# A change to a kernel

A Trainium2 kernel in Tile. Each change is traced through the code before it is run; then its result is given, and at the end why.

## The inputs

From the reference program:

~~~python
D_MODEL = 2048
BATCH = 1
SEQ = 256
DEPTH = 1
CHUNK = 64
N_HEADS_M = 4
HEAD_DIM_M = 256
D_M = N_HEADS_M * HEAD_DIM_M
N_HEADS_SB = 8
HEAD_DIM_SB = 128
D_SB = N_HEADS_SB * HEAD_DIM_SB
CONV_W = 4
D_FF = 5632
D_PLE = 256
Q_BLOCK = 128
ALPHA = (2.0 * DEPTH) ** 0.25
BETA = (8.0 * DEPTH) ** -0.25
LN_EPS = 1e-5
NEG_BIG = -1e30
F_BIAS_LO = 3.0
F_BIAS_HI = 6.0
IN_COLS = 4 * D_M + 2 * N_HEADS_M + 3 * D_SB + 2 * D_MODEL
kernel_name = "hybrid_mlstm_stickbreaking_macaron_deepnorm"
_drawn_inputs = setup_inputs
def setup_inputs(seed: int = 0) -> dict:
    key = jax.random.key(seed)
    ks = jax.random.split(key, 24)
    f32 = jnp.float32
    def nrm(k, shape, scale):
        return jax.random.normal(k, shape, f32) * scale
    col_scale = jnp.concatenate([
        jnp.ones((2 * D_M,), f32), jnp.full((D_M,), BETA, f32),
        jnp.ones((D_M + 2 * N_HEADS_M + 2 * D_SB,), f32), jnp.full((D_SB,), BETA, f32),
        jnp.ones((2 * D_MODEL,), f32)])
    f_bias = jnp.linspace(F_BIAS_LO, F_BIAS_HI, N_HEADS_M, dtype=f32)
    b_gates_m = jnp.concatenate([nrm(ks[5], (DEPTH, N_HEADS_M), 0.1),
                                 f_bias[None, :] + nrm(ks[6], (DEPTH, N_HEADS_M), 0.1)], axis=-1)
    return {
        "x": nrm(ks[0], (BATCH, SEQ, D_MODEL), 1.0),
        "p": nrm(ks[1], (DEPTH, BATCH, SEQ, D_PLE), 1.0),
        "ffn1_w1": nrm(ks[2], (DEPTH, D_MODEL, D_FF), D_MODEL ** -0.5),
        "ffn1_w3": nrm(ks[3], (DEPTH, D_MODEL, D_FF), D_MODEL ** -0.5),
        "ffn1_w2": nrm(ks[4], (DEPTH, D_FF, D_MODEL), BETA * D_FF ** -0.5),
        "ln1_g": 1.0 + nrm(ks[7], (DEPTH, D_MODEL), 0.02),
        "ln1_b": nrm(ks[8], (DEPTH, D_MODEL), 0.02),
        "w_in": nrm(ks[9], (DEPTH, D_MODEL, IN_COLS), D_MODEL ** -0.5) * col_scale,
        "b_gates_m": b_gates_m,
        "conv_m": nrm(ks[10], (DEPTH, CONV_W, 2 * D_M), CONV_W ** -0.5),
        "norm_m": 1.0 + nrm(ks[11], (DEPTH, D_M), 0.02),
        "w_up_m": nrm(ks[12], (DEPTH, D_M, D_MODEL), BETA * D_M ** -0.5),
        "w_up_sb": nrm(ks[13], (DEPTH, D_SB, D_MODEL), BETA * D_SB ** -0.5),
        "w_out": nrm(ks[14], (DEPTH, D_MODEL, D_MODEL), BETA * D_MODEL ** -0.5),
        "ln2_g": 1.0 + nrm(ks[15], (DEPTH, D_MODEL), 0.02),
        "ln2_b": nrm(ks[16], (DEPTH, D_MODEL), 0.02),
        "ffn2_w1": nrm(ks[17], (DEPTH, D_MODEL, D_FF), D_MODEL ** -0.5),
        "ffn2_w3": nrm(ks[18], (DEPTH, D_MODEL, D_FF), D_MODEL ** -0.5),
        "ffn2_w2": nrm(ks[19], (DEPTH, D_FF, D_MODEL), BETA * D_FF ** -0.5),
        "ln3_g": 1.0 + nrm(ks[20], (DEPTH, D_MODEL), 0.02),
        "ln3_b": nrm(ks[21], (DEPTH, D_MODEL), 0.02),
        "w_ple_gate": nrm(ks[22], (DEPTH, D_MODEL, D_MODEL), D_MODEL ** -0.5),
        "w_ple_proj": nrm(ks[23], (DEPTH, D_PLE, D_MODEL), D_PLE ** -0.5),
    }
def setup_inputs(seed=0):
    import zlib
    import numpy as np
    out = dict(_drawn_inputs(seed))
    spreads = {}
    factors = {'ln1_g': 3.088,
     'ln1_b': 2.885,
     'norm_m': 8.0,
     'ln2_g': 3.022,
     'ln2_b': 3.196,
     'ln3_g': 3.201,
     'ln3_b': 3.073}
    for name, (base, spread) in spreads.items():
        noise = np.random.default_rng([zlib.crc32(name.encode()), seed]).standard_normal(out[name].shape)
        drawn = base * np.exp(spread * noise) if base else spread * noise
        out[name] = jnp.asarray(drawn.astype(out[name].dtype))
    for name, factor in factors.items():
        out[name] = (out[name] * factor).astype(out[name].dtype)
    return out
~~~

## The kernel

This version passes the check below. Parts that the changes do not touch are left out, as marked.

~~~python
import heapq
from contextlib import ExitStack
import concourse.bass as bass
import concourse.tile as tile
from concourse import mybir
from concourse._compat import with_exitstack
F32 = mybir.dt.float32
F32R = mybir.dt.float32r
ACT = mybir.ActivationFunctionType
ALU = mybir.AluOpType
P = 128
S = 256
TT = S // P
D = 2048
FF = 5632
HM, DM = 4, 256
HS, DS = 8, 128
PLE = 256
ALPHA = 2.0 ** 0.25
EPS = 1e-5
COL = 512
PAGES = 44
TEMP_BUFS = 6
FORMED = 8
SPARE = 2
RAW_FFN, RAW_MIX, RAW_EDGE = 16, 5, 4
SPLIT_FFN, SPLIT_MIX, SPLIT_EDGE = 5, 6, 11
EDGE = 6
PSUM_BUFS = 6
SKEW = 6
WARM2 = 2
TURN_GAP = 3.4
DELAY = {
    "after": 14.0, "form": 14.0, "ln_turn": 5.0, "ln_step": 1.7, "h": 8.0, "silu": 6.0, "late": 9.0, "rest": 1.2, "mt": 3.2,
    "sbt": 4.6, "g0": 3.0, "g1": 4.0, "g2": 12.0, "cv0": 1.0, "cv1": 3.5, "cv2": 1.3,
    "m0": 3.0, "m1": 0.6, "m2": 0.6, "m3": 4.6, "m4": 4.6, "s0": 6.6, "s1": 6.7, "s2": 5.0,
}
class Sched:
    def __init__(self):
        self.now = 0.0
        self.heap = []
        self.count = 0
        self.slots = []
    def spawn(self, gen, delay=0.0):
        self.count += 1
        heapq.heappush(self.heap, (self.now + delay, self.count, gen))
    def spaced(self, gen, delay, gap):
        due = self.now + delay
        for t in sorted(self.slots):
            if abs(t - due) < gap - 1e-9:
                due = t + gap
        self.slots = [t for t in self.slots if t > self.now - gap] + [due]
        self.spawn(gen, due - self.now)
    def step(self):
        due, _, gen = heapq.heappop(self.heap)
        try:
            delay = next(gen)
        except StopIteration:
            return
        self.count += 1
        heapq.heappush(self.heap, (max(due, self.now) + delay, self.count, gen))
    def run(self):
        while self.heap and self.heap[0][0] <= self.now + 1e-9:
            self.step()
    def until(self, ready):
        while not ready():
            assert self.heap, "nothing left to run"
            self.step()
class ActT:
    def __init__(self, alloc, forms=None):
        self.alloc = alloc
        self.forms, self.whole = forms, {}
        self.tiles = {}
        self.left = {}
        self.users = {}
    def get(self, c, tt):
        if (c, tt) not in self.tiles:
            self.tiles[c, tt] = self.alloc()
            self.left[c, tt] = 4
        return self.tiles[c, tt]
    def mark(self, c, tt, n):
        self.left[c, tt] -= n
    def planned(self, c, tt):
        self.users[c, tt] = self.users.get((c, tt), 0) + 1
    def used(self, c, tt):
        self.users[c, tt] -= 1
        return self.users[c, tt] == 0
    def ready(self, c, tt):
        return self.left.get((c, tt)) == 0
class Raw:
    def __init__(self, src, cols, plus=None):
        self.src, self.cols, self.plus, self.tile = src, cols, plus, None
class Weight:
    def __init__(self, raw, loads, frees, make=None, after=None):
        self.raw, self.loads, self.frees, self.make, self.after = raw, loads, frees, make, after
        self.cols, self.uses, self.index, self.made = raw.cols, 0, None, False
        self.then = None
class Unit:
    def __init__(self, tile, tt, acc, act, chunk, sub, start, stop, done):
        self.tile, self.cols, self.tt, self.acc = tile, tile.cols, tt, acc
        self.act, self.chunk, self.sub = act, chunk, sub
        self.start, self.stop, self.done = start, stop, done
        self.onto = False
        tile.uses += 1
        act.planned(chunk, tt)
class Boundary:
    def __init__(self, mixer):
        self.mixer = mixer
def weave(main, side):
    n = sum(isinstance(u, Unit) for u in main)
    out, at, seen = [], 0, 0
    for u in main:
        out.append(u)
        if isinstance(u, Unit):
            seen += 1
            while at < len(side) and at * n < seen * len(side):
                if side[at] is not None:
                    out.append(side[at])
                at += 1
    return out
def flat(pairs):
    return [u for p in pairs for u in p]
def skewed(pairs):
    return [p[0] for p in pairs] + [p[1] for p in pairs]
# ... lines 125 to 131 left out
):
# ... lines 133 to 136 left out
    consts = ctx.enter_context(tc.tile_pool(name="consts", bufs=1))
    res_pool = ctx.enter_context(tc.tile_pool(name="res", bufs=1))
    page_pool = ctx.enter_context(tc.tile_pool(name="page", bufs=PAGES))
    temp_pool = ctx.enter_context(tc.tile_pool(name="temp", bufs=TEMP_BUFS))
    small = ctx.enter_context(tc.tile_pool(name="small", bufs=4))
    ps_pool = ctx.enter_context(tc.tile_pool(name="ps", bufs=PSUM_BUFS, space=bass.MemoryType.PSUM))
    seed_pool = ctx.enter_context(tc.tile_pool(name="seed", bufs=1, space=bass.MemoryType.PSUM))
    ctx.enter_context(tc.manual_schedule())
    seeded = [seed_pool.tile([P, COL], F32, name=f"seeded{k}") for k in range(2)]
    sched = Sched()
    temps = [0]
    def temp():
        sched.until(lambda: temps[0] < TEMP_BUFS)
        temps[0] += 1
        return temp_pool.tile([P, COL], F32, name="temp", tag="temp")
    def drop(n=1):
        temps[0] -= n
    def misc(shape):
        return ps_pool.tile(shape, F32, name="ms", tag="ps")
    def big(shape=(P, 1024)):
        return page_pool.tile(list(shape), F32, name="big", tag="page")
    pages = [0]
    def act_tile():
        pages[0] += 1
        return page_pool.tile([P, 2, 4, P], F32R, name="actT", tag="page")
    tables = {ACT.Silu: "silu_and_others", ACT.Sigmoid: "sigmoid_and_others", ACT.Sqrt: "sqrt_and_others",
              ACT.Exp: "natural_log_exp_and_others", ACT.Ln: "natural_log_exp_and_others"}
    table = [None]
    def use_table(func):
        if func in tables and tables[func] != table[0]:
            table[0] = tables[func]
            nc.scalar.preload_act_table_set(table[0])
    def activate(out, in_, func, **kw):
        use_table(func)
        nc.scalar.activation(out, in_, func, **kw)
    ones = consts.tile([P, P], F32, name="ones")
    nc.vector.memset(ones[:], 1.0)
    ident = consts.tile([P, P], F32, name="ident")
    nc.gpsimd.affine_select(ident[:], ones[:], pattern=[[-1, P]], compare_op=ALU.is_equal,
                            fill=0.0, base=0, channel_multiplier=1)
    eps = consts.tile([P, 1], F32, name="eps")
    nc.vector.memset(eps[:], EPS)
    xres = [res_pool.tile([P, D], F32, name=f"xres{t}") for t in range(TT)]
    def load_x(c, t):
        cs = slice(c * COL, (c + 1) * COL)
        nc.sync.dma_start(out=xres[t][:, cs], in_=x[t * P:(t + 1) * P, cs])
    tri = consts.tile([P, P], F32, name="tri")
    nc.gpsimd.affine_select(tri[:], ones[:], pattern=[[-1, P]], compare_op=ALU.is_ge,
                            fill=0.0, base=0, channel_multiplier=1)
    def split_psum(hi, lo, ps):
        nc.scalar.copy(hi, ps)
        nc.vector.tensor_tensor(out=lo, in0=ps, in1=hi, op=ALU.subtract)
    def transposed(src, act, c, t):
        ps = misc([P, 4, P])
        for k in range(4):
            nc.tensor.transpose(ps[:, k], src[:, k * P:(k + 1) * P], ident[:])
        dst = act.get(c, t)
        nc.scalar.copy(dst[:, 0], ps[:])
        if act.forms:
            if c not in act.whole:
                act.whole[c] = big()
                pages[0] += 1
            nc.scalar.copy(act.whole[c][:, t * COL:(t + 1) * COL], ps.rearrange("q k s -> q (k s)"))
        nc.vector.tensor_tensor(out=dst[:, 1], in0=ps[:], in1=dst[:, 0], op=ALU.subtract)
        act.mark(c, t, 4)
        if act.forms and all(act.ready(c, h) for h in range(TT)):
            sched.spawn(form_turn(act, c), DELAY["form"] + 3.0 * c)
    def form_turn(act, c):
        a = [act.whole[c][:, t * COL:(t + 1) * COL] for t in range(TT)]
        s12, s34 = temp(), temp()
        l, r = slice(0, 2 * P), slice(2 * P, 4 * P)
        nc.vector.tensor_tensor(out=s12[:, l], in0=a[1][:, l], in1=a[1][:, r], op=ALU.subtract)
        nc.vector.tensor_tensor(out=s12[:, r], in0=s12[:, l], in1=a[0][:, l], op=ALU.subtract)
        nc.vector.tensor_tensor(out=s34[:, l], in0=a[0][:, l], in1=a[1][:, l], op=ALU.subtract)
        nc.vector.scalar_tensor_tensor(out=s34[:, r], in0=a[0][:, r], scalar=-1.0, in1=s12[:, r],
                                       op0=ALU.mult, op1=ALU.subtract)
        yield 4.0
        pages[0] -= 1
        for h, src in enumerate((s12, s34)):
            dst = act.forms.get(c, h)
            split_psum(dst[:, 0], dst[:, 1], src.rearrange("q (k s) -> q k s", s=P))
            drop()
            act.forms.mark(c, h, 4)
    def rows_of(w, r, col0, cols):
        return Raw(w[r:r + 2 * P, col0:col0 + cols].rearrange("(k p) c -> p k c", p=P), cols)
    def plain(raw):
        return Weight(raw, [raw], [raw])
    def group(w, rows, col0, cols, act, done):
        accs = [{} for _ in range(TT)]
        pairs = []
        for i, r in enumerate(rows):
            tile = plain(rows_of(w, r, col0, cols))
            pairs.append([Unit(tile, t, accs[t], act, r // COL, r % COL // P,
                               i == 0, i == len(rows) - 1, done) for t in range(TT)])
        return pairs
    def seven(wa, wb, rows, col0, cols, act, done):
        n = rows // (4 * P)
        banks = {k: {} for k in "XEBW"}
        def unit(m, i, tile, src, half, sub, bank, first):
            u = Unit(tile, half, banks[bank], src, i, sub, first and i == 0, i == n - 1,
                     lambda ps, t, m=m: done(m, banks))
            u.onto = not first
            return u
        def quarter(w, i, sub):
            return rows_of(w, (4 * i + sub) * P, col0, cols)
        def grow(raw, src):
            def load():
                nc.gpsimd.dma_start(out=raw.tile[:, :, :cols], in_=src.src, accum_op=ALU.add)
            return load
        def plus(a, b):
            def make():
                nc.vector.tensor_tensor(out=a.tile[:, :, :cols], in0=a.tile[:, :, :cols], in1=b.tile[:, :, :cols],
                                        op=ALU.add)
            return make
        one, five, six, two, four, rest = [], [], [], [], [], []
        for i in range(n):
            t, b21 = quarter(wa, i, 0), quarter(wa, i, 2)
# ... lines 254 to 256 left out
            one.append(unit(1, i, w1, act, 0, 0, "X", True))
            five.append(unit(5, i, w5, act.forms, 0, 0, "E", True))
            six.append(unit(6, i, w6, act.forms, 0, 2, "B", False))
            two.append(unit(2, i, Weight(b21, [b21], []), act, 0, 2, "X", False))
            four.append(unit(4, i, Weight(t, [], [t, b21], plus(t, b21)), act, 1, 2, "E", False))
            b12, b22 = quarter(wb, i, 0), quarter(wb, i, 2)
            rest.append(unit(7, i, Weight(b12, [b12, b22], [b12], plus(b12, b22)), act.forms, 1, 0, "W", False))
            rest.append(unit(3, i, Weight(b22, [], [b22]), act.forms, 1, 2, "B", False))
        return one, five, six, two, four, rest
    def chained(parts):
        out = list(parts[0][0]) + [None] * FORMED
        for j, (_, five, six, two, four, rest) in enumerate(parts):
            ahead = list(parts[j + 1][0]) if j + 1 < len(parts) else []
            n = len(five)
            out += five + [None] * 3 + six + two[:1]
            for i in range(n):
                out += two[i + 1:i + 2] + four[i:i + 1] + (ahead[i - 2:i - 1] if i >= 2 else [])
            ahead = ahead[n - 2:]
            for i, u in enumerate(rest):
                out += [u] + ahead[i:i + 1]
        return out
    program = []
    def boundary(mixer):
        program.append(Boundary(mixer))
    class Norm:
        def __init__(self, g, b, act, after):
            self.g_in, self.b_in, self.act, self.after = g, b, act, after
            self.stats, self.half = {}, {}
        def load(self):
            use_table(ACT.Sqrt)
            self.g, self.b = [big(), big()], [big(), big()]
            for k in range(2):
                ks = slice(k * 1024, (k + 1) * 1024)
                nc.sync.dma_start(out=self.g[k][:], in_=self.g_in[ks].partition_broadcast(P))
                nc.sync.dma_start(out=self.b[k][:], in_=self.b_in[ks].partition_broadcast(P))
        def chunk(self, t, c):
            if t not in self.stats:
                self.stats[t] = small.tile([P, 4, 6], F32, name="stats", tag="stats")
            nc.vector.bn_stats(out=self.stats[t][:, c], in_=xres[t][:, c * COL:(c + 1) * COL])
            if c == 3:
                sched.spawn(self.finish(t))
        def finish(self, t):
            mv = small.tile([P, 2], F32, name="mv", tag="mv")
            nc.vector.bn_aggr(out=mv[:], in_=self.stats[t][:])
            rstd = small.tile([P, 1], F32, name="rstd", tag="rstd")
            activate(rstd[:], mv[:, 1:2], ACT.Sqrt, bias=eps[:, 0:1])
            nc.vector.reciprocal(out=rstd[:], in_=rstd[:])
            for c in range(4):
                xs = xres[t][:, c * COL:(c + 1) * COL]
                gs = slice((c % 2) * COL, (c % 2 + 1) * COL)
                nc.vector.tensor_scalar(out=xs, in0=xs, scalar1=mv[:, 0:1], scalar2=rstd[:, 0:1],
                                        op0=ALU.subtract, op1=ALU.mult)
                nc.vector.tensor_tensor(out=xs, in0=xs, in1=self.g[c // 2][:, gs], op=ALU.mult)
                nc.vector.tensor_tensor(out=xs, in0=xs, in1=self.b[c // 2][:, gs], op=ALU.add)
                sched.spawn(self.turn(t, c), DELAY["ln_turn"])
                yield DELAY["ln_step"]
        def turn(self, t, c):
            xs = xres[t][:, c * COL:(c + 1) * COL]
            transposed(xs, self.act, c, t)
            if self.after:
                yield DELAY["after"]
                self.after(xs)
            return
            yield
    def scaled(xs):
        nc.gpsimd.tensor_scalar(out=xs, in0=xs, scalar1=ALPHA, scalar2=None, op0=ALU.mult)
    def ffn(w1, w3, w2, act, norm, skew=True, ahead=()):
        n = FF // COL
        hT = ActT(act_tile)
        def turn(src, c, t):
            transposed(src, hT, c, t)
            drop()
            return
            yield
        def up(c):
            s = {}
            def gate(ps, t):
                s[t] = temp()
                activate(s[t][:], ps, ACT.Silu)
            def hidden(ps, t):
                nc.vector.tensor_tensor(out=s[t][:], in0=ps, in1=s[t][:], op=ALU.mult)
                sched.spaced(turn(s[t], c, t), DELAY["h"] + 2.0 * t, TURN_GAP)
            return group(w1, range(0, D, 2 * P), c * COL, COL, act, gate), group(w3, range(0, D, 2 * P), c * COL, COL, act, hidden)
        def up7(c):
            s = {}
            def both(out, a, b, op):
                nc.vector.tensor_tensor(out=out, in0=a, in1=b, op=op)
            def done(m, banks):
                ps = {k: v["ps"][:] for k, v in banks.items() if v}
                if m == 5:
                    e = temp()
                    nc.scalar.copy(e[:], ps["E"])
                    banks["B"]["ps"], banks["W"]["ps"] = seeded
                    both(banks["B"]["ps"][:], ps["X"], e[:], ALU.subtract)
                    drop()
                elif m == 6:
                    nc.scalar.copy(banks["W"]["ps"][:], ps["B"])
                elif m == 4:
                    s[1] = temp()
                    nc.scalar.copy(s[1][:], ps["E"])
                elif m == 2:
                    s[0] = temp()
                    sched.spawn(silu(s[0], ps["X"]), DELAY["silu"])
                elif m == 7:
                    both(s[1][:], ps["W"], s[1][:], ALU.add)
                    sched.spawn(silu(s[1], s[1][:]), DELAY["silu"])
                elif m == 3:
                    nc.vector.scalar_tensor_tensor(out=s[0][:], in0=ps["B"], scalar=-1.0, in1=s[0][:],
                                                   op0=ALU.mult, op1=ALU.mult)
                    sched.spaced(turn(s[0], c, 0), DELAY["h"], TURN_GAP)
                    sched.spawn(late(ps["W"]), DELAY["late"])
            def silu(out, src):
                activate(out[:], src, ACT.Silu)
                return
                yield
            def late(w):
                nc.vector.scalar_tensor_tensor(out=s[1][:], in0=w, scalar=-1.0, in1=s[1][:],
                                               op0=ALU.mult, op1=ALU.mult)
                sched.spaced(turn(s[1], c, 1), DELAY["h"], TURN_GAP)
                return
                yield
            return seven(w1, w3, D, c * COL, COL, act, done)
        def down(*chunks):
            pairs = []
            for g in range(D // COL):
                def add(ps, t, g=g):
                    xs = xres[t][:, g * COL:(g + 1) * COL]
                    nc.vector.scalar_tensor_tensor(out=xs, in0=ps, scalar=0.5, in1=xs,
                                                   op0=ALU.mult, op1=ALU.add)
                    if n - 1 in chunks:
                        norm.chunk(t, g)
                pairs += group(w2, [c * COL + r for c in chunks for r in (0, 2 * P)], g * COL, COL, hT, add)
            return pairs
        gate, hidden = zip(*(up(c) for c in (0, 5, 8)))
        program.extend((skewed(gate[0][:SKEW]) if skew else flat(gate[0][:SKEW])) + flat(gate[0][SKEW:]))
        rest, tail = down(9), down(10)
        main = flat(hidden[0] + gate[1] + down(0) + hidden[1] + down(1) + down(2) + down(5) + down(3) + gate[2] + down(4)
                    + hidden[2] + down(6) + down(7, 8))
        program.extend(main[:8] + weave(main[8:], chained([up7(c) for c in (1, 2, 3, 4, 6, 7, 9, 10)])))
        program.append(norm.load)
        program.extend(ahead)
        program.extend(flat(rest) + flat(tail[:-SKEW]) + skewed(tail[-SKEW:]))
        boundary(True)
    xT = ActT(act_tile, ActT(act_tile))
    def start(c, t):
        xs = xres[t][:, c * COL:(c + 1) * COL]
        transposed(xs, xT, c, t)
        scaled(xs)
        return
        yield
    x1T = ActT(act_tile)
    norm1 = Norm(ln1_g[0], ln1_b[0], x1T, None)
    ffn(ffn1_w1[0], ffn1_w3[0], ffn1_w2[0], xT, norm1, skew=False, ahead=[lambda: mixer_setup()])
    st = {}
    flags = set()
    def mixer_setup():
        st["sel"] = big()[0:HM, 0:HM * P].rearrange("q (h s) -> q h s", s=P)
        nc.vector.memset(st["sel"], 1.0)
        nc.gpsimd.affine_select(st["sel"], st["sel"], pattern=[[-1, HM], [0, P]], compare_op=ALU.is_equal,
                                fill=0.0, base=0, channel_multiplier=1)
        raw = temp()
        nc.sync.dma_start(out=raw[0:64, 0:P], in_=conv_m[0].rearrange("j (b q) -> (j b) q", q=P))
        st["cw"] = small.tile([P, 64], F32, name="cw", bufs=1)
        st["bi"] = small.tile([HM, 1], F32, name="bi", bufs=1)
        st["bf"] = small.tile([HM, 1], F32, name="bf", bufs=1)
        bg = b_gates_m[0].rearrange("(a h) -> a h", h=HM)
        nc.sync.dma_start(out=st["bi"][:], in_=bg[0].rearrange("(h o) -> h o", o=1))
        nc.sync.dma_start(out=st["bf"][:], in_=bg[1].rearrange("(h o) -> h o", o=1))
        def later():
            yield 12.0
            ps = misc([P, 64])
            nc.tensor.transpose(ps[:], raw[0:64, 0:P], ident[0:64, 0:64])
            nc.vector.tensor_copy(out=st["cw"][:], in_=ps[:])
            drop()
            flags.add("cw")
        sched.spawn(later())
    def wait(*names):
        while not all(f in flags for f in names):
            yield 0.6
    sq0 = 2 * DM * HM + 2 * DM * HM + 2 * HM
    def sb_columns(ps, t, first, count):
        for which in range(3):
            lo, hi = max(first, 8 * which), min(first + count, 8 * which + 8)
            if lo >= hi:
                continue
            name = ("sq", "sk", "sv")[which]
            src = ps[:, (lo - first) * DS:(hi - first) * DS]
            if which == 2:
                if (name, t) not in st:
                    st[name, t] = big()
                cs = slice((lo - 16) * DS, (hi - 16) * DS)
                nc.scalar.copy(st[name, t][:, cs], src)
                flags.update((name, t, h - 16) for h in range(lo, hi))
            else:
                stage = temp()
                nc.scalar.copy(stage[:, :(hi - lo) * DS], src)
                sched.spawn(sb_turn(name, t, stage, lo - 8 * which, hi - lo), DELAY["sbt"])
    def sb_turn(name, t, stage, h0, n):
        ps = misc([P, 4, P])
        for k in range(n):
            nc.tensor.transpose(ps[:, k], stage[:, k * P:(k + 1) * P], ident[:])
        a = h0
        while a < h0 + n:
            b = min(h0 + n, (a // 4 + 1) * 4)
            if (name, "T", a // 4) not in st:
                st[name, "T", a // 4] = big().rearrange("q (h s) -> q h s", s=S)
            nc.vector.tensor_copy(out=st[name, "T", a // 4][:, a % 4:a % 4 + b - a, t * P:(t + 1) * P],
# ... lines 464 to 470 left out
    def gates_done(ps, t):
        stage_g[t] = small.tile([P, 2 * HM], F32, name="gst", tag="gst", bufs=2)
        nc.scalar.copy(stage_g[t][:], ps[:, 0:2 * HM])
        sb_columns(ps[:, 2 * HM:], t, 0, 2)
        if t == TT - 1:
            sched.spawn(gates(), DELAY["g0"])
    def gates():
        ps = misc([HM, 2, S])
# ... lines 479 to 481 left out
        rows = big()
# ... lines 483 to 487 left out
        activate(sp, sp, ACT.Exp, scale=-1.0)
        activate(sp, sp, ACT.Ln, bias=ones[0:HM, 0:1])
# ... lines 490 to 499 left out
        ps = misc([P, 2, TT, HM])
# ... lines 501 to 503 left out
        st["a"] = small.tile([P, TT, HM], F32, name="aT", bufs=1)
        st["em"] = small.tile([P, TT, HM], F32, name="em", bufs=1)
# ... lines 506 to 508 left out
    def qk_done(which, g):
        stage = {}
        def done(ps, t):
            stage[t] = temp()
            nc.scalar.copy(stage[t][:], ps)
            if t == TT - 1:
                sched.spawn(conv(which, g, stage), DELAY["cv0"])
        return done
    def conv(which, g, stage):
        yield from wait("cw")
        for e in range(2):
            h = 2 * g + e
# ... lines 521 to 525 left out
            if ("qk", h) not in st:
                st["qk", h] = page_pool.tile([P, 2, 2, S], F32, name="qk", tag="page")
# ... lines 528 to 542 left out
    def v_done(g):
        def done(ps, t):
            st["v", t, g] = big()[:, 0:2 * (DM + 1)].rearrange("q (h d) -> q h d", d=DM + 1)
            nc.vector.memset(st["v", t, g][:, :, DM:], 1.0)
            nc.scalar.copy(st["v", t, g][:, :, 0:DM], ps.rearrange("q (h d) -> q h d", d=DM))
            flags.add(("v", t, g))
        return done
    def load_norm_m():
        st["nm"] = big()
        nc.sync.dma_start(out=st["nm"][:], in_=norm_m[0].partition_broadcast(P))
    def mo_done(g):
        def done(ps, t):
            if ("mo", t) not in st:
                st["mo", t] = big()
            cs = slice(g * COL, (g + 1) * COL)
            activate(st["mo", t][:, cs], ps, ACT.Sigmoid)
            nc.gpsimd.tensor_tensor(out=st["mo", t][:, cs], in0=st["mo", t][:, cs],
                                    in1=st["nm"][:, cs], op=ALU.mult)
            flags.add(("mo", t, g))
        return done
    ymT, ysbT = ActT(act_tile), ActT(act_tile)
    def diag(tl):
        return tl[:, 0:512].rearrange("q (a s) -> q a s", s=S)[:, :, 0:P]
    def mlstm(h):
        yield from wait("gates", ("qk", 0, h), ("qk", 1, h), ("v", 0, h // 2), ("v", 1, h // 2))
        d = temp()
        ps = misc([P, S])
# ... lines 570 to 577 left out
        ps = misc([P, 3 * P])
# ... lines 579 to 585 left out
        mv = small.tile([P, TT, 2], F32, name="hmv", tag="hmv")
        r = small.tile([P, TT], F32, name="hr", tag="hr")
# ... lines 588 to 600 left out
        for t in range(TT):
            stats = small.tile([P, 6], F32, name="hst", tag="hst")
            nc.vector.bn_stats(out=stats[:], in_=hs[:, t])
            nc.vector.bn_aggr(out=mv[:, t], in_=stats[:])
        rstd = small.tile([P, TT, 1], F32, name="hrs", tag="hrs")
        activate(rstd[:], mv[:, :, 1:2], ACT.Sqrt, bias=eps[:, 0:1])
        yield DELAY["m3"]
        yield from wait(("mo", 0, h // 2), ("mo", 1, h // 2))
        nc.vector.reciprocal(out=rstd[:], in_=rstd[:])
        for t in range(TT):
# ... lines 611 to 623 left out
    def stick(h):
        yield from wait(*[(n, t, h) for n in ("sq", "sk", "sv") for t in range(TT)])
        q, k = st["sq", "T", h // 4][:, h % 4], st["sk", "T", h // 4][:, h % 4]
        ps = misc([P, 3 * P])
# ... lines 628 to 640 left out
        ps = misc([P, 3 * P])
# ... lines 642 to 649 left out
        ps = misc([P, S])
# ... lines 651 to 658 left out
    def in_sequence(gens):
        for g in gens:
            yield from g
    head = group(w_in, range(0, D, 2 * P), 0, COL, x1T, qk_done(0, 0))
    program.extend(skewed(head[:SKEW]) + flat(head[SKEW:]))
    program.extend(flat(group(w_in, range(0, D, 2 * P), 4096, 2 * HM + 2 * DS, x1T, gates_done)))
    for which, g in ((0, 1), (1, 0), (1, 1)):
        program.extend(flat(group(w_in, range(0, D, 2 * P), which * 1024 + g * COL, COL, x1T, qk_done(which, g))))
    program.append(load_norm_m)
    program.append(lambda: [sched.spawn(in_sequence([mlstm(a), mlstm(a + 1)])) for a in (0, 2)])
    for g in range(2):
        program.extend(flat(group(w_in, range(0, D, 2 * P), 2048 + g * COL, COL, x1T, v_done(g))))
    for g in range(2):
        program.extend(flat(group(w_in, range(0, D, 2 * P), 3072 + g * COL, COL, x1T, mo_done(g))))
    first = 2
    for n in (4, 4, 4, 4, 4, 2):
        program.extend(flat(group(w_in, range(0, D, 2 * P), sq0 + first * DS, n * DS, x1T,
                                  lambda ps, t, f=first, n=n: sb_columns(ps, t, f, n))))
        first += n
        if first == 18:
            program.append(lambda: [sched.spawn(in_sequence([stick(a), stick(a + 2), stick(a + 4), stick(a + 6)]))
                                    for a in (0, 1)])
    mergedT = ActT(act_tile)
    ga0 = sq0 + 3 * HS * DS
    gt = {}
    def gate_done(g, half):
        def done(ps, t):
            if (g, t) not in gt:
                gt[g, t] = big()
            activate(gt[g, t][:, half * COL:(half + 1) * COL], ps, ACT.Sigmoid)
        return done
    def up_done(g, half):
        def done(ps, t):
            a = gt[g, t][:, half * COL:(half + 1) * COL]
            nc.vector.tensor_tensor(out=a, in0=ps, in1=a, op=ALU.mult)
            if half:
                m = gt[g, t][:, 0:COL]
                nc.vector.tensor_tensor(out=m, in0=m, in1=a, op=ALU.add)
                if g == 3:
                    sched.spawn(merge_turn(g, t), DELAY["mt"])
        return done
    def merge_turn(g, t):
        transposed(gt[g, t], mergedT, g, t)
        return
        yield
    def branch(g, half):
        return flat(group(w_in, range(0, D, 2 * P), ga0 + half * D + g * COL, COL, x1T, gate_done(g, half)))
    def ups(g):
        return (flat(group(w_up_m, range(0, HM * DM, 2 * P), g * COL, COL, ymT, up_done(g, 0)))
                + flat(group(w_up_sb, range(0, HS * DS, 2 * P), g * COL, COL, ysbT, up_done(g, 1))))
    program.extend(branch(0, 0) + branch(0, 1) + branch(1, 0) + branch(1, 1))
    program.extend(ups(0) + ups(1))
    program.extend(branch(2, 0) + branch(2, 1) + ups(2))
    program.extend(branch(3, 0) + branch(3, 1))
    program.append(lambda: [sched.spawn(merge_turn(g, t), 1.0 + 2.0 * g + t) for g in range(3) for t in range(TT)])
    program.extend(ups(3))
    x2T = ActT(act_tile, ActT(act_tile))
    norm2 = Norm(ln2_g[0], ln2_b[0], x2T, scaled)
    def out_done(g):
        def done(ps, t):
            xs = xres[t][:, g * COL:(g + 1) * COL]
            nc.vector.scalar_tensor_tensor(out=xs, in0=xs, scalar=ALPHA, in1=ps, op0=ALU.mult, op1=ALU.add)
            norm2.chunk(t, g)
        return done
    for g in range(4):
        pairs = group(w_out, range(0, D, 2 * P), g * COL, COL, mergedT, out_done(g))
        if g == 3:
            program.extend(flat(pairs[:-SKEW]) + skewed(pairs[-SKEW:]))
        else:
            program.extend(flat(pairs))
        if g == 1:
            program.append(norm2.load)
    boundary(False)
    x3T = ActT(act_tile)
    norm3 = Norm(ln3_g[0], ln3_b[0], x3T, None)
    ffn(ffn2_w1[0], ffn2_w3[0], ffn2_w2[0], x2T, norm3)
    pT = ActT(act_tile)
    proj = {}
    def load_p():
        for t in range(TT):
            raw = temp()
            nc.sync.dma_start(out=raw[:, 0:PLE], in_=p[t * P:(t + 1) * P])
            sched.spawn(turn_p(raw, t), 8.0)
    def turn_p(raw, t):
        ps = misc([P, 2, P])
        for k in range(2):
            nc.tensor.transpose(ps[:, k], raw[:, k * P:(k + 1) * P], ident[:])
        dst = pT.get(0, t)
        split_psum(dst[:, 0, 0:2], dst[:, 1, 0:2], ps[:])
        pT.mark(0, t, 4)
        drop()
        return
        yield
    def proj_done(g):
        def done(ps, t):
            if (g // 2, t) not in proj:
                proj[g // 2, t] = big()
            nc.scalar.copy(proj[g // 2, t][:, (g % 2) * COL:(g % 2 + 1) * COL], ps)
        return done
    def ple_done(c0, n):
        def done(ps, t):
            cs = slice(c0, c0 + n)
            y = temp()[:, :n]
            activate(y, ps, ACT.Sigmoid)
            nc.vector.tensor_tensor(out=y, in0=y, in1=proj[c0 // 1024, t][:, c0 % 1024:c0 % 1024 + n], op=ALU.mult)
            nc.vector.tensor_tensor(out=y, in0=y, in1=xres[t][:, cs], op=ALU.add)
            nc.sync.dma_start(out=out[t * P:(t + 1) * P, cs], in_=y)
            drop()
        return done
    at = len(program) - 24
    program.insert(at, load_p)
    for g in range(4):
        program.extend(flat(group(w_ple_proj[0], range(0, PLE, 2 * P), g * COL, COL, pT, proj_done(g))))
    for c0, n in ((0, COL), (512, COL), (1024, COL), (1536, 256), (1792, 256)):
        program.extend(flat(group(w_ple_gate[0], range(0, D, 2 * P), c0, n, x3T, ple_done(c0, n))))
    def warm(n):
        ps = misc([P, P])
        for _ in range(n):
            nc.tensor.matmul(ps[:], ones[:], ones[:], start=True, stop=True)
    for ps in seeded:
        for k in range(4):
            nc.tensor.matmul(ps[:, k * P:(k + 1) * P], ones[:], ones[:], start=k == 0, stop=k == 3)
    weights, edges = [], []
    for u in program:
        if isinstance(u, Boundary):
            edges.append((len(weights), u.mixer))
        elif isinstance(u, Unit) and u.tile.index is None:
            u.tile.index = len(weights)
            weights.append(u.tile)
    raws = [r for w in weights for r in w.loads]
    splits = {}
    pos = {"load": 0, "split": 0, "at": 0, "raw": 0}
    def mixing():
        j = pos["split"]
        return any(-EDGE <= j - e < EDGE for e, _ in edges) or [m for e, m in edges if e <= j][-1:] == [True]
    def limits(j):
        if any(-EDGE <= j - e < EDGE for e, _ in edges):
            return RAW_EDGE, SPLIT_EDGE
        mixer = [m for e, m in edges if e <= j][-1:] == [True]
        return (RAW_MIX, SPLIT_MIX) if mixer else (RAW_FFN, SPLIT_FFN)
    def pieces(j):
        return [slice(0, 1), slice(1, 2)] if j == 0 else [slice(0, 2)]
    def loads(most=len(raws)):
        while (pos["load"] < most and pos["raw"] < (4 if pos["at"] < 6 else limits(pos["split"])[0])
               and (mixing() or pages[0] + pos["raw"] + 2 * limits(pos["split"])[1] < PAGES - SPARE)):
            j = pos["load"]
            r = raws[j]
            r.tile = page_pool.tile([P, 2, COL], F32, name="raw", tag="page")
            for ks in pieces(j):
                nc.sync.dma_start(out=r.tile[:, ks, :r.cols], in_=r.src[:, ks])
                if j == 0 and ks.start == 0:
                    load_x(0, 1)
            if r.plus is not None:
                nc.gpsimd.dma_start(out=r.tile[:, :, :r.cols], in_=r.plus, accum_op=ALU.add)
            pos["load"] += 1
            pos["raw"] += 1
    def make(j):
        if j >= len(weights):
            return
        w = weights[j]
        if w.after is not None and w.after.index >= pos["split"]:
            return
        if w.make and not w.made and all(r.tile is not None for r in w.loads):
            w.make()
            w.made = True
    def split_one():
        j = pos["split"]
        w = weights[j]
        make(j)
        assert w.made or not w.make
        r = w.raw.tile[:, :, :w.cols]
        splits[j] = [page_pool.tile([P, 2, COL], F32R, name="split", tag="page") for _ in range(2)]
        hi, lo = (h[:, :, :w.cols] for h in splits[j])
        for ks in pieces(j):
            nc.scalar.copy(hi[:, ks], r[:, ks])
            make(j + 1)
            if weights[min(j + 1, len(weights) - 1)].made or not weights[min(j + 1, len(weights) - 1)].make:
                make(j + 2)
            nc.vector.tensor_tensor(out=lo[:, ks], in0=r[:, ks], in1=hi[:, ks], op=ALU.subtract)
        if w.then:
            w.then()
        pos["split"] += 1
        pos["raw"] -= len(w.frees)
        for r in w.frees:
            r.tile = None
        loads()
    def splits_due():
        most = pos["at"] + 3 if pos["at"] < 8 else len(weights)
        while pos["split"] < most and len(splits) < limits(pos["split"])[1]:
            split_one()
    for c in range(4):
        if c == 0:
            load_x(0, 0)
            loads(1)
        for t in range(TT):
            if c:
                load_x(c, t)
# ... lines 856 to 859 left out
    sched.now = 0.02
# ... lines 861 to 863 left out
    for u in program:
# ... lines 865 to 874 left out
        if u.start:
            u.acc["ps"] = ps_pool.tile([P, COL], F32, name="mm", tag="ps")
        ps = u.acc["ps"][:, :u.cols]
# ... lines 878 to 895 left out
_INS = ["x", "p", "ffn1_w1", "ffn1_w3", "ffn1_w2", "ln1_g", "ln1_b", "w_in", "b_gates_m", "conv_m", "norm_m",
        "w_up_m", "w_up_sb", "w_out", "ln2_g", "ln2_b", "ffn2_w1", "ffn2_w3", "ffn2_w2", "ln3_g", "ln3_b",
        "w_ple_gate", "w_ple_proj"]
_OUTS = [((1, S, D), "float32")]
def kernel(**inputs):
# ... lines 901 to 905 left out
    for name in _INS:
        a = np.ascontiguousarray(inputs[name])
        arrays[f"in_{name}_dram"] = a
        args.append(nc.dram_tensor(f"in_{name}_dram", a.shape, mybir.dt.from_np(a.dtype), kind="ExternalInput").ap())
    for i, (shape, dtype) in enumerate(_OUTS):
        dt = mybir.dt.from_np(np.dtype(dtype))
        args.append(nc.dram_tensor(f"out_{i}_dram", shape, dt, kind="ExternalOutput").ap())
# ... lines 913 to 917 left out
~~~

## The check

Each version is built for the chip and then run in the instruction-level simulator with its race detector on. The run must end, and the outputs must be finite and agree with the reference within bounds. A version can fail by a data race, a semaphore race, a deadlock, NaN or inf, wrong values, a read of memory that it has not written, or a refusal by the build. The simulator fills memory that was never written with NaN and refuses most reads of bytes that still belong to an earlier tile. Tile gives a tile its slot at its first write; tiles of one tag take their slots in the order in which the code first writes them, while other ready work may be reordered; a deadlock over slots is found when the kernel is built.

## Change 1, to the kernel above

~~~diff
--- before.py
+++ after.py
@@ -25,13 +25,13 @@
 SPARE = 2
 RAW_FFN, RAW_MIX, RAW_EDGE = 16, 5, 4
 SPLIT_FFN, SPLIT_MIX, SPLIT_EDGE = 5, 6, 11
-EDGE = 6
+EDGE = 8
 PSUM_BUFS = 6
-SKEW = 6
+SKEW = 8
 WARM2 = 2
 TURN_GAP = 3.4
 DELAY = {
-    "after": 14.0, "form": 14.0, "ln_turn": 5.0, "ln_step": 1.7, "h": 8.0, "silu": 6.0, "late": 9.0, "rest": 1.2, "mt": 3.2,
+    "gb": 12.0, "form": 14.0, "ln_turn": 3.4, "ln_step": 0.7, "h": 8.0, "silu": 6.0, "late": 9.0, "rest": 1.2, "mt": 3.2,
     "sbt": 4.6, "g0": 3.0, "g1": 4.0, "g2": 12.0, "cv0": 1.0, "cv1": 3.5, "cv2": 1.3,
     "m0": 3.0, "m1": 0.6, "m2": 0.6, "m3": 4.6, "m4": 4.6, "s0": 6.6, "s1": 6.7, "s2": 5.0,
 }
@@ -193,11 +193,15 @@
         dst = act.get(c, t)
         nc.scalar.copy(dst[:, 0], ps[:])
         if act.forms:
-            if c not in act.whole:
-                act.whole[c] = big()
-                pages[0] += 1
-            nc.scalar.copy(act.whole[c][:, t * COL:(t + 1) * COL], ps.rearrange("q k s -> q (k s)"))
+            nc.scalar.copy(whole(act, c, t), ps.rearrange("q k s -> q (k s)"))
         nc.vector.tensor_tensor(out=dst[:, 1], in0=ps[:], in1=dst[:, 0], op=ALU.subtract)
+        finished(act, c, t)
+    def whole(act, c, t):
+        if c not in act.whole:
+            act.whole[c] = big()
+            pages[0] += 1
+        return act.whole[c][:, t * COL:(t + 1) * COL]
+    def finished(act, c, t):
         act.mark(c, t, 4)
         if act.forms and all(act.ready(c, h) for h in range(TT)):
             sched.spawn(form_turn(act, c), DELAY["form"] + 3.0 * c)
@@ -279,9 +283,10 @@
     def boundary(mixer):
         program.append(Boundary(mixer))
     class Norm:
-        def __init__(self, g, b, act, after):
-            self.g_in, self.b_in, self.act, self.after = g, b, act, after
-            self.stats, self.half = {}, {}
+        def __init__(self, g, b, act, alpha, delay, step):
+            self.g_in, self.b_in, self.act = g, b, act
+            self.alpha, self.delay, self.step = alpha, delay, step
+            self.stats, self.left = {}, 8
         def load(self):
             use_table(ACT.Sqrt)
             self.g, self.b = [big(), big()], [big(), big()]
@@ -289,6 +294,19 @@
                 ks = slice(k * 1024, (k + 1) * 1024)
                 nc.sync.dma_start(out=self.g[k][:], in_=self.g_in[ks].partition_broadcast(P))
                 nc.sync.dma_start(out=self.b[k][:], in_=self.b_in[ks].partition_broadcast(P))
+            raw = temp()
+            n = D // P
+            nc.sync.dma_start(out=raw[0:n, 0:P], in_=self.g_in.rearrange("(c q) -> c q", q=P))
+            nc.sync.dma_start(out=raw[n:2 * n, 0:P], in_=self.b_in.rearrange("(c q) -> c q", q=P))
+            sched.spawn(self.columns(raw, n), DELAY["gb"])
+        def columns(self, raw, n):
+            ps = misc([P, 2 * n])
+            nc.tensor.transpose(ps[:], raw[0:2 * n, 0:P], ident[0:2 * n, 0:2 * n])
+            self.gb = small.tile([P, 2, n], F32, name="gb", tag="gb", bufs=1)
+            nc.vector.tensor_copy(out=self.gb[:], in_=ps.rearrange("q (a c) -> q a c", c=n))
+            drop()
+            return
+            yield
         def chunk(self, t, c):
             if t not in self.stats:
                 self.stats[t] = small.tile([P, 4, 6], F32, name="stats", tag="stats")
@@ -303,21 +321,44 @@
             nc.vector.reciprocal(out=rstd[:], in_=rstd[:])
             for c in range(4):
                 xs = xres[t][:, c * COL:(c + 1) * COL]
-                gs = slice((c % 2) * COL, (c % 2 + 1) * COL)
                 nc.vector.tensor_scalar(out=xs, in0=xs, scalar1=mv[:, 0:1], scalar2=rstd[:, 0:1],
                                         op0=ALU.subtract, op1=ALU.mult)
-                nc.vector.tensor_tensor(out=xs, in0=xs, in1=self.g[c // 2][:, gs], op=ALU.mult)
-                nc.vector.tensor_tensor(out=xs, in0=xs, in1=self.b[c // 2][:, gs], op=ALU.add)
                 sched.spawn(self.turn(t, c), DELAY["ln_turn"])
                 yield DELAY["ln_step"]
         def turn(self, t, c):
-            xs = xres[t][:, c * COL:(c + 1) * COL]
-            transposed(xs, self.act, c, t)
-            if self.after:
-                yield DELAY["after"]
-                self.after(xs)
+            act = self.act
+            ps = misc([P, 4, P])
+            for k in range(4):
+                nc.tensor.transpose(ps[:, k], xres[t][:, (4 * c + k) * P:(4 * c + k + 1) * P], ident[:])
+            y = whole(act, c, t) if act.forms else temp()[:]
+            for k in range(4):
+                activate(y[:, k * P:(k + 1) * P], ps[:, k], ACT.Identity, scale=self.gb[:, 0, 4 * c + k:4 * c + k + 1],
+                         bias=self.gb[:, 1, 4 * c + k:4 * c + k + 1])
+            dst = act.get(c, t)
+            split_psum(dst[:, 0], dst[:, 1], y.rearrange("q (k s) -> q k s", s=P))
+            if not act.forms:
+                drop()
+            finished(act, c, t)
+            self.left -= 1
+            if self.left == 0:
+                sched.spawn(self.rows(), self.delay)
             return
             yield
+        def rows(self):
+            for c in range(4):
+                for t in range(TT):
+                    xs = xres[t][:, c * COL:(c + 1) * COL]
+                    gs = slice((c % 2) * COL, (c % 2 + 1) * COL)
+                    g, b = self.g[c // 2][:, gs], self.b[c // 2][:, gs]
+                    if self.alpha is None:
+                        nc.vector.tensor_tensor(out=xs, in0=xs, in1=g, op=ALU.mult)
+                        nc.vector.tensor_tensor(out=xs, in0=xs, in1=b, op=ALU.add)
+                    else:
+                        nc.vector.scalar_tensor_tensor(out=xs, in0=xs, scalar=self.alpha, in1=g,
+                                                       op0=ALU.mult, op1=ALU.mult)
+                        nc.vector.scalar_tensor_tensor(out=xs, in0=b, scalar=self.alpha, in1=xs,
+                                                       op0=ALU.mult, op1=ALU.add)
+                    yield self.step
     def scaled(xs):
         nc.gpsimd.tensor_scalar(out=xs, in0=xs, scalar1=ALPHA, scalar2=None, op0=ALU.mult)
     def ffn(w1, w3, w2, act, norm, skew=True, ahead=()):
@@ -405,7 +446,7 @@
         return
         yield
     x1T = ActT(act_tile)
-    norm1 = Norm(ln1_g[0], ln1_b[0], x1T, None)
+    norm1 = Norm(ln1_g[0], ln1_b[0], x1T, None, 30.0, 6.0)
     ffn(ffn1_w1[0], ffn1_w3[0], ffn1_w2[0], xT, norm1, skew=False, ahead=[lambda: mixer_setup()])
     st = {}
     flags = set()
@@ -713,7 +754,7 @@
     program.append(lambda: [sched.spawn(merge_turn(g, t), 1.0 + 2.0 * g + t) for g in range(3) for t in range(TT)])
     program.extend(ups(3))
     x2T = ActT(act_tile, ActT(act_tile))
-    norm2 = Norm(ln2_g[0], ln2_b[0], x2T, scaled)
+    norm2 = Norm(ln2_g[0], ln2_b[0], x2T, ALPHA, 24.0, 5.0)
     def out_done(g):
         def done(ps, t):
             xs = xres[t][:, g * COL:(g + 1) * COL]
@@ -730,7 +771,7 @@
             program.append(norm2.load)
     boundary(False)
     x3T = ActT(act_tile)
-    norm3 = Norm(ln3_g[0], ln3_b[0], x3T, None)
+    norm3 = Norm(ln3_g[0], ln3_b[0], x3T, None, 6.0, 2.6)
     ffn(ffn2_w1[0], ffn2_w3[0], ffn2_w2[0], x2T, norm3)
     pT = ActT(act_tile)
     proj = {}
~~~

### Trace

1. Hunks in order.
- Constants: EDGE 6→8, SKEW 6→8, new delay "gb" 12, "ln_turn" 3.4, "ln_step" 0.7. These move the page limits and the unit order.
- `transposed`: code moves into `whole` and `finished`; tag "page", counter `pages`.
- `Norm.__init__`: alpha, delay, step, `left` = 8.
- `load`: one `temp()`, two DMAs into `raw[0:16]` and `raw[16:32]`. `columns`: PSUM tag "ps" [128,32], `gb` [128,2,16], tag "gb", bufs 1.
- `finish`: gain and bias multiply removed. `turn`: four transposes, four Identity activations, `split_psum` from SBUF. `rows`: gain and bias applied late on `xres`.
- Three constructors: delay/step 30/6, 24/5 with ALPHA, 6/2.6.

2. Refactor. In `transposed` the instructions and their order stay as before. In `turn`, `whole` allocates and writes before `act.get`, and each page is written in allocation order. "after" has no remaining printed use, since `self.after` is removed.

3. Gain columns. n = 16. `raw[c, q] = g[128c+q]`, `raw[16+c, q] = b[128c+q]`. The transpose gives `ps[q, j]`, and "(a c)" with c=16 gives `gb[q,0,c]` = g and `gb[q,1,c]` = b. In `turn`, `ps[:, k]` has feature 128(4c+k)+q on partition q, so index 4c+k fits: c=0 gives 0..3, c=2 gives 8..11, c=3 gives 12..15. The transpose reads only `raw[0:32, 0:128]`, which the two DMAs cover. Its operands start at partition 0 and the output is 128 bytes per partition of one bank.

4. Legality. The Trainium skill, ScalarE: Activation LUTs, says scale and bias may be [128,1] pointer operands and that identity sits in every table set. ScalarE reads PSUM and writes fp32 SBUF. `split_psum` then has ScalarE write F32R `hi`, and VectorE subtracts with both inputs in SBUF from partition 0, so both start in one quadrant. The `rows` operands `xs`, `g`, `b` also start at partition 0. `gb` adds 128 bytes per partition.

5. Algebra. With alpha: (xhat·α)·g, then b·α + that, is α(xhat·g+b), which matches the removed chain plus `scaled`. For norm1, `out_done` applies `scalar=ALPHA` itself, so None is right. For norm2, `act.whole` holds y, the post-affine transposed value, as before, and `form_turn` is spawned by `finished`.

6. Does `self.gb` exist before the first `turn`? `columns` is due 12 after `norm.load`. In `ffn`, `rest` (16 units) and `tail` follow. With SKEW 8 all 8 tail pairs are skewed, so chunk 3 of t=0 comes 8 units later, 24 units after the load. For norm2 the load precedes g=2 (16 units) and 8 units of g=3. The clock advance per unit is in the left-out lines 865 to 895. A unit is two k-blocks of split matmuls at 512 columns, several 216 ns matmuls, so about 1 to 1.3 if the clock is microseconds. That puts the turn well past 12. The `until` heap order also runs `columns` first whenever its due time is earlier.

7. Slot for `gb`. There is one slot and three allocations. norm2's `gb` waits for norm1's eight turns, which `left` shows were all traced before the mixer's units could finish. That gives no cycle. The temp held for 12 is counted by `temps` and dropped in `columns`.

8. Skew. Can `skewed` with 8 pairs hold more than the split limit? All t=0 units run before any t=1 unit, so 8 weights stay split. The tail's 8 weights are the last before the boundary: j−e = −8..−1, inside EDGE 8, with limit SPLIT_EDGE 11. The head's are 0..7, also inside. In the tail, pairs are 2 per group, so four t=0 accumulators finish in turn, with two pairs each. PSUM use does not grow. `gate[0][SKEW:]` and `head[SKEW:]` become empty and `pairs[:-8]` of the 8-pair w_out group is empty, all valid. For the first ffn `skew=False`.

9. Is `rows` ordered after the reads of xhat? It is spawned only at `self.left == 0`, after all eight turns have traced their transposes. Tile orders the write after those reads.

10. Is `rows` traced before the next user of `xres`? Trace order defines the value, so this is the risky part.
- norm1: it starts at 30 and the last chunk is at 30+7·6 = 72 after the last turn. The next reader is `out_done`, over 300 units later.
- norm2: chunks (c,t) come at 24, 29, 34, …, 59. The first `add` is in `down(0)`. Before it come the second half of gate[0], hidden[0] (16 units), gate[1] (16), plus woven side units. The side list has 8×28 units plus gaps, against about 150 main units, so about 1.5 side units per main unit. Thus 8 + 8 + 24 main + about 28 side units, some 65 units, precede the first add on (c=0,t=0), whose row is due at 24. The add on (3,1) comes about 16 main and 25 side units later, against 59. Even at 0.7 per unit the order holds.
- norm3: the rows come at 6, 8.6, …, 24.2. `ple_done(0)` reads `xres[0][:, 0:512]` at the end of a 16-unit group that needs chunk 3 of x3T. The group is `flat`, so units alternate t=0, t=1, and the t=1 units wait on the t=1 turns. Those are spawned at spacing 0.7, so all four land within about 2.1. After turn (1,3) more than 14 units remain before the first done, well over 12 against 6 and 8.6. Later groups finish every 16 units, against rows every 5.2; the 256-column groups need c=3 at 21.6 and 24.2, three groups later. This margin is the thinnest and rests on the unprinted clock.

11. Page pressure. `self.g` and `self.b`, four pages, now stay live until `rows` ends, up to 72 into the mixer and 59 into ffn2. The page ring has 44 slots. In the edge window: 22 split + 4 raw + 8 x1T + 4 g/b + sel + up to 4 hT = 43. For norm2: 22 + 4 + 4 + 8 x2T + 4 whole = 42, and 44 while two mergedT pages remain. Those are released as the last w_out units finish, independent of the turns. After the edge in ffn2: the `loads` guard keeps pages + raw + 10 below 42, and it does not count g/b. The worst case is 42 + 4 = 46 until `rows` ends. The instructions of `rows` sit on VectorE behind split subtracts, which could wait for a slot that only `rows` frees. Early in ffn2 `pages[0]` is about 16 to 18 and raw is capped at 16, so the guard does bind, giving up to 46. But the edge limit holds raw at 4 until weight e+8, and a stalled raw load blocks only the sync queue, while earlier raws and splits are consumed and free slots. A cycle is possible but is not shown by the printed lines.

12. Weighing. Shapes, indices, operands and algebra close. No fault is certain. The possible ones, by order met, are a slot deadlock at build from step 11 and wrong values from a late `rows` in step 10. The riskiest new access is `ple_done` reading `xres[t][:, cs]`. It is closed by `Norm(..., None, 6.0, 2.6)` scheduling the row before the first group ends. The forecast is a pass.

Verdict before the run: it passes the check (chance of passing: 66 in 100).

### Result

The version deadlocked.

~~~text
DeadlockException: Deadlock detected!
Tile actT_11545 (needed by I-11546, InstTensorCopy from kernel.py::187) is waiting for a slot of tag 'page' of pool 'page' (bufs=44); all of that tag's slots are held by actT_11392, actT_11417, actT_11442, actT_11491, big_11098, big_11099, big_11100, big_11101, big_11387, big_11412, big_11437, big_11486, raw_11373, raw_11399, raw_11424, raw_11449, raw_11451, raw_11453, raw_11455, raw_11457, raw_11459, raw_11461, raw_11463, raw_11465, raw_11467, raw_11469, raw_11471, raw_11473, split_11245, split_11246, split_11263, split_11264, split_11285, split_11286, split_11356, split_11357, split_11369, s [cut]
If the tiles on a line above must be live at the same time, raise bufs= for their tag or give some of them another tag.
  line 954, in kernel: with tile.TileContext(nc) as tc:
~~~

## Trying a fix

Line 187 is the `hi` copy in `split_psum`. The four `big_1109x`/`1110x` pages are norm2's g and b; four `big` and `actT` pairs are its t=0 turns, and 16 are raws. The cut remainder is 16 pages, likely eight splits. `actT_11545` is then x2T's first t=1 tile. Step 11 suspected g/b, but set aside 10 split pages. `SKEW = 8` keeps eight weights split until t=1 units, which need this tile. At split e+8, RAW_FFN lets 13 raws load together. Demand is 16+16+8+4+4 = 48 of 44; six skewed weights with g/b released early needed 40. Late `rows` and `SKEW` together set it off. Raw prefetch must stay low while g/b live; capping it there keeps both goals. norm1 and norm3 share `load`, so they get the cap.

~~~diff
--- before.py
+++ after.py
@@ -25,4 +25,5 @@
 SPARE = 2
 RAW_FFN, RAW_MIX, RAW_EDGE = 16, 5, 4
+RAW_HELD = 8
 SPLIT_FFN, SPLIT_MIX, SPLIT_EDGE = 5, 6, 11
 EDGE = 8
@@ -157,4 +158,5 @@
         return page_pool.tile(list(shape), F32, name="big", tag="page")
     pages = [0]
+    held = [0]
     def act_tile():
         pages[0] += 1
@@ -290,4 +292,5 @@
         def load(self):
             use_table(ACT.Sqrt)
+            held[0] += 1
             self.g, self.b = [big(), big()], [big(), big()]
             for k in range(2):
@@ -360,4 +363,5 @@
                                                        op0=ALU.mult, op1=ALU.add)
                     yield self.step
+            held[0] -= 1
     def scaled(xs):
         nc.gpsimd.tensor_scalar(out=xs, in0=xs, scalar1=ALPHA, scalar2=None, op0=ALU.mult)
@@ -841,5 +845,5 @@
         return [slice(0, 1), slice(1, 2)] if j == 0 else [slice(0, 2)]
     def loads(most=len(raws)):
-        while (pos["load"] < most and pos["raw"] < (4 if pos["at"] < 6 else limits(pos["split"])[0])
+        while (pos["load"] < most and pos["raw"] < (4 if pos["at"] < 6 else min(limits(pos["split"])[0], RAW_HELD if held[0] else RAW_FFN))
                and (mixing() or pages[0] + pos["raw"] + 2 * limits(pos["split"])[1] < PAGES - SPARE)):
             j = pos["load"]
~~~

With eight raws the stuck point needs 8+16+8+4+4 = 40 pages. After the forms, 8+10+16+4 = 38 leaves six for hT. The new risk is too few raws for `seven`: if the left-out lines grow `t` in place, four `t` and two `b21` are held at most, six of eight. At norm3, 22+4+8+4+2+4 = 44 leaves no slack. Late `rows` could still give wrong values. A pass is favoured. Chance of passing: 70 in 100.

The patched version passed the check.

The patch cures the fault for the check; the patched version was not run on a chip. It gives up raw prefetch depth: eight, not sixteen, while g and b live. "Demand is 48" is an upper sum: the message shows 44 held and one waiting, and the c=0 t=1 units can release splits before later turns need pages. The 16 pages called the cut remainder are nine printed splits and seven pages that the cut hides. "Late `rows` and `SKEW` together" leaves out `EDGE = 8`: `limits` allows `SPLIT_EDGE` = 11 up to weight e+7, so eight weights can be split before the limit drops to 5. Which of the constants would be enough alone was not run. The norm1 and norm3 caps were not tested alone. The guard in `loads` still omits g and b. Counting them would not have been enough: with `pages[0]` near 8, 8 + 4 + 15 + 10 = 37 < 42 still admits the sixteenth raw, because the guard allows for 10 split pages where 16 are held and leaves out the x2T pages still to come.

## Why change 1 failed

The rule comes from the message: a tile waits until a slot of its tag is released, so some holder's release must not depend on the waiting tile. Before the change, `finish` read `self.g` and `self.b` for chunk (t, c) before it spawned `self.turn(t, c)`, and `EDGE = 6` with `SKEW = 6` kept two weights fewer split. The guard's undercount was there already, but those lines left it room.

On a chip. The build stops while the instructions are being ordered, so no program exists and nothing reaches a chip.

The trace in hindsight. Step 11 reached 46 against 44 and then dismissed it: "the edge limit holds raw at 4 until weight e+8". It took `pos["split"]` to track consumption. `splits_due` runs up to SPLIT_EDGE = 11 weights ahead, more than EDGE = 8, so `pos["split"]` can reach e+8 while the turns are pending.

"a stalled raw load blocks only the sync queue" misses the danger: pages of one tag are first written in code order, so raw loads that were not stalled took slots ahead of the `actT` page. The sum 46 also kept splits at 10 pages. "the guard does bind" fails at the switch: with `pages[0]` near 8, an estimate since the lines that lower it are not printed, 8 + 15 + 10 = 33 < 42 admits the sixteenth raw. "earlier raws and splits are consumed and free slots" is false there too, because the skewed weights wait for the t=1 turns.

Step 10 miscounts the weave, though not in a way that led to the deadlock: `main[8:]` holds 216 units, not about 150, and the side list holds 224 units and 32 gaps, so there are about 1.2 side entries per main unit, not 1.5.

Step 12 listed this deadlock first by order met, called the read in `ple_done` the riskiest access, and forecast a pass.

To carry over. When a change moves the last read of tiles in a shared tag to after a later allocation of that tag, or keeps more tiles of that tag live at once, check that the kernel's prefetch guard counts them, and add up the live slots at the point where the prefetch limits switch. A sum above `bufs` closes only by naming a holder whose release does not depend on the waiting tile.
